# A change to a kernel

A Trainium2 kernel in raw Bass. Each change is traced through the code before it is run; then its result is given, and at the end why.

## The inputs

From the reference program:

~~~python
D_MODEL = 1024
BATCH = 1
SEQ = 512
DEPTH = 1
DEC_BATCH = 8
DEC_SEQ = 1
PAST_LEN = 1024
PAGE_SIZE = 128
LRU_WIDTH = D_MODEL
LRU_BLOCKS = 16
LRU_BLOCK = LRU_WIDTH // LRU_BLOCKS
CONV_W = 4
LRU_C = 8.0
N_HEADS = 16
N_KV = 4
GROUP = N_HEADS // N_KV
HEAD_DIM = 64
WINDOW = 128
NEG_INF = -1e30
N_GROUPS = 4
EXPERTS_PER_GROUP = 8
N_EXPERTS = N_GROUPS * EXPERTS_PER_GROUP
TOP_K = 2
EXPERT_FF = D_MODEL // 2
MOE_BLOCK = 128
ALPHA = (2 * DEPTH) ** 0.25
BETA = (8 * DEPTH) ** -0.25
LN_EPS = 1e-5
SPLITS = (LRU_WIDTH, LRU_WIDTH, N_HEADS * HEAD_DIM, N_KV * HEAD_DIM, N_KV * HEAD_DIM, D_MODEL, D_MODEL)
IN_WIDTH = sum(SPLITS)
kernel_name = "hawk_swa_sink_hiermoe_deepnorm_step"
~~~

The reference program's inputs, by name, type and shape:

~~~text
x_prompt: float32 [1, 512, 1024]
x_sample: float32 [8, 1, 1024]
cache_k: float32 [8, 128, 4, 64]
cache_v: float32 [8, 128, 4, 64]
state_conv: float32 [8, 3, 1024]
state_lru_h: float32 [8, 1024]
w_in: float32 [1024, 5632]
b_in: float32 [5632]
w_conv: float32 [4, 1024]
b_conv: float32 [1024]
w_rg: float32 [16, 64, 64]
b_rg: float32 [16, 64]
w_ig: float32 [16, 64, 64]
b_ig: float32 [16, 64]
lru_lambda: float32 [1024]
sinks: float32 [16]
w_lru_out: float32 [1024, 1024]
w_attn_out: float32 [1024, 1024]
w_o: float32 [1024, 1024]
ln1_g: float32 [1024]
ln1_b: float32 [1024]
w_group: float32 [1024, 4]
b_group: float32 [4]
w_router: float32 [1024, 32]
b_router: float32 [32]
w_gate: float32 [32, 1024, 512]
w_up: float32 [32, 1024, 512]
w_down: float32 [32, 512, 1024]
ln2_g: float32 [1024]
ln2_b: float32 [1024]
~~~

## The kernel

This version passes the check below. Parts that the changes do not touch are left out, as marked.

~~~python
from contextlib import ExitStack
import concourse.bass as bass
from concourse import mybir
F32 = mybir.dt.float32
F32R = mybir.dt.float32r
BF16 = mybir.dt.bfloat16
U32 = mybir.dt.uint32
I32 = mybir.dt.int32
ALU = mybir.AluOpType
ACT = mybir.ActivationFunctionType
AX = mybir.AxisListType
P = 128
D = 1024
KT = D // P
SEQ = 512
NS = 8
T = SEQ + NS
HT = T // 2
TT = 5
ROWS = [P, P, P, P, NS]
CONV = 4
NQ, NKV, GRP, HD, WIN = 16, 4, 4, 64, 128
NB = SEQ // WIN
# ... lines 24 to 33 left out
XPW = 3 + SEQ + NS * CONV
XCW = XPW - 3
XS = SEQ + 3
BODY = 6
# ... lines 38 to 43 stand in the diff
         + [("gl", i) for i in range(4, 8)] + [("lo", i) for i in range(4, 8)]
         + [("ga", i) for i in range(4)] + [("ao", i) for i in range(4)]
         + [("ga", i) for i in range(4, 8)] + [("ao", i) for i in range(4, 8)]
         + [("wo", i) for i in range(8)])
NT = len(TILES)
FIRST = {kind: min(t for t in range(NT) if TILES[t][0] == kind) for kind in dict(TILES)}
W_IN_COL = {"lx": 0, "ly": D, "q": 2 * D, "k": 3 * D, "v": 3 * D + 256, "gl": 3 * D + 512, "ga": 4 * D + 512}
BROW = {"lx": 0, "ly": 8, "q": 16, "k": 24, "v": 26, "gl": 28, "ga": 36}
R_WCONV, R_BCONV, R_BRG, R_BIG, R_LAM, NVEC = 44, 76, 84, 92, 100, 108
LAST = {"lx": "act", "k": "act", "v": "act", "q": "act", "ly": "act", "gl": "act", "ga": "act",
        "lo": "dve", "ao": "dve", "wo": "act"}
AFTER = {}
def _place(t, *steps):
# ... lines 57 to 77 stand in the diff
    STEPS += AFTER.get(_t, [])
def build(nc, A, O):
    ctx = ExitStack()
    with ctx:
        base = 16512
        def at(name, shape, dt, off):
            return nc.alloc_sbuf_tensor_at(name, shape, dt, offset=base + off)
        def sem(name):
            return ctx.enter_context(nc.semaphore(name))
        KB2 = T * 4
        oA, oB, oC, oD = 0, 33280, 67328, 102144
        oE, oF, oG, oH, oI, oJ = 126720, 139136, 147456, 172032, 188416, 204800
# ... lines 90 to 92 left out
        attH = at("attH", [P, 8, T], F32R, oB)
        vT = at("vT", [P, 2, T], F32, oB + 6 * KB2)
        gT = at("gT", [P, 8, XCW], F32, oB + 8 * KB2)
        attL = at("attL", [P, 8, T], F32R, oB + 8 * KB2)
# ... lines 97 to 102 left out
        vec = at("vec", [NVEC, P], F32, oC + 4096 * 5)
        st = at("st", [32, D], F32, oC + 4096 * 6)
        xp = at("xp", [P, 8, XPW], F32, oD)
# ... lines 106 to 111 left out
        vtok = at("vtok", [P, NB, 256], F32, oE + 4 * KB2)
# ... lines 113 to 115 left out
        oc = at("oc", [XPW - SEQ, D], F32, oF)
        qz = at("qz", [P, 16, 32], F32, oF)
# ... lines 118 to 125 stand in the diff
        kwin = at("kwin", [P, 256], F32, oI + 12288)
        snew = at("snew", [NS, 512], F32, oI + 13312)
# ... lines 128 to 135 stand in the diff
        colh = at("colh", [P, 16], F32, oJ + 1984)
        sk8 = at("sk8", [P, NQ], F32, oJ + 2048)
# ... lines 138 to 141 left out
        lam = at("lam", [P, 4, 8], F32, oJ + 2496)
# ... lines 143 to 212 left out
        pair = [ctx.enter_context(nc.psum_tensor(f"ps{n}", [P, 2, 512], F32)) for n in range(4)]
        flat = [p[:, :, :].rearrange("p a b -> p (a b)") for p in pair]
        bank = [pair[n // 2][:, n % 2, :] for n in range(8)]
# ... lines 216 to 219 left out
        s_vec, s_st, s_wg, s_snk, s_snr = sem("vec_loaded"), sem("state_loaded"), sem("gate_w_loaded"), sem("sinks_loaded"), sem("row_sinks_loaded")
# ... lines 221 to 225 left out
        s_vT, s_col = sem("vectors_transposed"), sem("vectors_in_columns")
        s_stT, s_stc = sem("states_transposed"), sem("states_placed")
        s_cf = sem("decay_ready")
        s_lamE = sem("lambda_exp")
        s_lam = sem("lambda_ready")
        s_hi, s_lo = sem("w_hi"), sem("w_lo")
        s_proj = sem("tile_projected")
        s_eva, s_evd = sem("tile_read_by_act"), sem("tile_read_by_dve")
        s_cv = sem("conv_done")
        s_gate = sem("gates_projected")
        s_sig = sem("gates_activated")
# ... lines 237 to 242 left out
        s_ocT, s_ocv, s_ohT, s_ohv = sem("conv_state_T"), sem("conv_state"), sem("h_T"), sem("h_state")
        s_kv_out = sem("kv_stored")
        s_oc_out, s_oh_out = sem("conv_stored"), sem("h_stored")
        s_copy = sem("cache_copied")
        s_ck, s_cv_ld = sem("cache_k_loaded"), sem("cache_v_loaded")
        s_sc, s_ttr, s_nm = sem("scores"), sem("scores_masked"), sem("neg_max")
        s_ex, s_nrm = sem("exps"), sem("probs")
        s_tr, s_pa, s_pd = sem("probs_T"), sem("probs_T_by_act"), sem("probs_T_by_dve")
        s_pv, s_atth, s_attl = sem("attended"), sem("att_hi"), sem("att_lo")
        s_skT, s_ska, s_skd = sem("cache_T"), sem("cache_T_act"), sem("cache_T_dve")
        s_qz, s_ss, s_sm, s_se, s_sn = sem("sample_q"), sem("sample_scores"), sem("sample_max"), sem("sample_exp"), sem("sample_probs")
        s_spT, s_spc, s_spv, s_sah, s_sal = sem("sample_pT"), sem("sample_pT_copied"), sem("sample_pv"), sem("sample_att_hi"), sem("sample_att_lo")
# ... lines 255 to 275 left out
        s_z2, s_sd2, s_y2, s_y3 = sem("ln2_stats"), sem("ln2_root"), sem("ln2_scaled"), sem("y_ready")
        s_yo = [sem(f"y_stored{n}") for n in range(2)]
# ... lines 278 to 284 stand in the diff
        def emptied(t):
# ... lines 286 to 301 stand in the diff
            return ap[:, SEQ + 3:XCW + 3:CONV] if False else ap[:, XS:XCW:CONV]
        NUNIT = len(_UNITS)
        def uses(i, c, r):
# ... lines 305 to 325 stand in the diff
            w_ao = A["w_attn_out"].rearrange("(P a h c) n -> P a c h n", P=2, a=2, h=4)
            w_o = A["w_o"].rearrange("(k p) n -> p k n", p=P)
            def half_chunk(hc):
# ... lines 329 to 340 stand in the diff
                            sp.dma_start(dst[a * HD:(a + 1) * HD, 4 * p2:4 * p2 + 4, :],
                                         w_ao[p2, a, :, :, i * P:i * P + 256]).then_inc(s, 16)
                else:
# ... lines 344 to 353 stand in the diff
                blocks = src.rearrange("(k a) i j -> a i k j", a=2)
                for a in range(2):
                    sp.dma_start(dst[a * HD:(a + 1) * HD, :, a * HD:(a + 1) * HD], blocks[a, :, :, :]).then_inc(s_wg, 16)
            sp.dma_start(sk8[:, :], A["sinks"].rearrange("(a n) -> a n", a=1).to_broadcast([P, NQ])).then_inc(s_snk, 16)
            def chunk(c, e, j):
                n = 3 * j + c
                if c < 2:
                    src = A["w_gate" if c == 0 else "w_up"][bass.ds(e, 1), :, :]
                    src = src.rearrange("e (h p j) f -> p (e h) (j f)", h=2, p=P)
                    dst = slot[n][:, :, :].rearrange("p (h j) f -> p h (j f)", h=2)
                else:
                    src = A["w_down"][bass.ds(e, 1), :, :].rearrange("e (p j) d -> p (e j d)", p=P)
                    dst = slot[n][:, :, :].rearrange("p a b -> p (a b)")
                sp.dma_start(dst, src).then_inc(s_wx[n], 16)
            for hc in range(2, NT // 2):
                half_chunk(hc)
                if hc == 30:
                    sp.wait_ge(s_proj, 56)
                    chunk(0, 0, 0)
                    chunk(1, 0, 0)
                if hc == 32:
                    sp.wait_ge(s_proj, 60)
                    chunk(2, 0, 0)
                    chunk(0, 1, 1)
            sp.wait_ge(s_pv, NUNIT)
            for dst, src in ((lnG, A["ln1_g"]), (lnB, A["ln1_b"])):
                sp.dma_start(dst[:, :], src.rearrange("(a n) -> a n", a=1).to_broadcast([P, D])).then_inc(s_ln, 16)
            sp.wait_ge(s_rec, 8)
            sp.dma_start(wr[:, :, 0:NG], A["w_group"].rearrange("(k p) n -> p k n", p=P)).then_inc(s_ln, 16)
            sp.dma_start(wr[:, :, NG:], A["w_router"].rearrange("(k p) n -> p k n", p=P)).then_inc(s_ln, 16)
            sp.dma_start(rb[:, 0:NG], A["b_group"].rearrange("(a n) -> a n", a=1).to_broadcast([P, NG])).then_inc(s_ln, 16)
            sp.dma_start(rb[:, NG:], A["b_router"].rearrange("(a n) -> a n", a=1).to_broadcast([P, NE])).then_inc(s_ln, 16)
# ... lines 386 to 441 left out
            for n in range(TT):
# ... lines 443 to 446 left out
                dst = O["y_prompt"][0, n * P:(n + 1) * P, :] if n < 4 else O["y_sample"][:, 0, :]
# ... lines 448 to 615 left out
        def _(pe):
            mm = nc.tensor.matmul
            def passes(out_of, hi, lo, rhs_h, rhs_l):
                last = None
                for k in range(KT):
                    for n, (w, x) in enumerate(((hi, rhs_h), (hi, rhs_l), (lo, rhs_h))):
                        for a in range(2):
                            last = mm(out_of[:, a, 0:HT], w[:, k, :], x[:, k, a * HT:(a + 1) * HT],
                                      start=(k == 0 and n == 0), stop=(k == KT - 1 and n == 2))
                return last
            pe.wait_ge(s_cst, 3)
            for n in range(TT):
                r = ROWS[n]
                pe.wait_ge(s_x[n], 16)
                if n >= 2:
                    pe.wait_ge(s_xl, n - 1)
# ... lines 632 to 644 stand in the diff
                if t == 0:
                    pe.wait_ge(s_xl, TT)
                if kind == "lo" and i == 0:
                    pe.wait_ge(s_rec, 8)
                if kind == "ao" and i == 0:
                    pe.wait_ge(s_attl, NUNIT)
# ... lines 651 to 653 left out
                    pe.wait_ge(s_mg, 8)
                pe.wait_ge(s_hi, t + 1)
# ... lines 656 to 662 stand in the diff
                    pe.wait_ge(s_stc, 2)
                    pe.wait_ge(s_col, 1)
                else:
                    pe.wait_ge(s_sig, 3 * i - 1)
# ... lines 667 to 672 left out
            def kv():
                pe.wait_ge(s_sig, 3 * 7 + 2)
                pe.wait_ge(*emptied(11))
# ... lines 676 to 683 left out
            def conv_state():
                pe.wait_ge(s_kvd, 2)
                for k in range(KT):
                    last = nc.tensor.transpose(flat[2][0:XPW - SEQ, k * P:(k + 1) * P], xp[:, k, SEQ:XPW], ident[:, :])
# ... lines 688 to 708 stand in the diff
                for h in range(GRP):
                    last = mm(pair[2][:, h // 2, (h % 2) * 256 + lo:(h % 2) * 256 + 256], qT[:, 4 * p2 + h, n * P:(n + 1) * P],
                              kz[:, p2, par, (n - 1) * P + lo:(n + 1) * P], start=True, stop=True)
                last.then_inc(s_sc, 1)
            def probs_t(u, par):
                p2, n = _UNITS[u]
                pe.wait_ge(s_nrm, 4 * (2 * u + par + 1))
                m = 2 * u + par
                if m == 0:
                    pe.wait_ge(s_kva, 1)
# ... lines 719 to 724 stand in the diff
                for kt in range(2):
                    if n == 0 and kt == 0:
                        continue
                    for h in range(GRP):
                        to = 6 + (kt if n else h // 2)
                        last = nc.tensor.transpose(bank[to][:, h * P:(h + 1) * P], sS[par][:, h, kt * P:(kt + 1) * P], ident[:, :])
# ... lines 731 to 749 stand in the diff
                    pe.wait_ge(s_skd, 1)
                for b in range(4 * r, 4 * r + 4):
                    for p2 in range(2):
                        last = nc.tensor.transpose(bank[6 + p2][:, (b % 4) * P:(b % 4 + 1) * P], cK[:, b, p2 * P:(p2 + 1) * P], ident[:, :])
                last.then_inc(s_skT, 1)
            def sample_scores():
# ... lines 756 to 758 left out
                pe.wait_ge(s_ohv, 2)
                for m in range(16):
                    last = mm(bank[4][32 * (m % 4):32 * (m % 4) + 32, (m // 4) * P:(m // 4 + 1) * P], qz[:, m, :],
                              kS[:, m % 2, m // 2, :], start=True, stop=True)
# ... lines 763 to 771 stand in the diff
                pe.wait_ge(s_cv_ld, 32)
                for m in range(16):
                    last = mm(bank[6][:, m * 8:(m + 1) * 8], cV[:, m // 2, (m % 2) * P:(m % 2 + 1) * P],
                              pTs[:, m // 4, 32 * (m % 4):32 * (m % 4) + 8], start=True, stop=True)
                last.then_inc(s_spv, 1)
            for step in STEPS:
                what, args = step[0], step[1:]
# ... lines 779 to 918 left out
                    pe.wait_ge(s_ov["h"], i + 1)
                    product_down(bank[5], hT[0], slot[2], s_ov["y"])
# ... lines 921 to 938 stand in the diff
                both = ps[:, :, 0:HT]
                if LAST[kind] == "act":
                    act.wait_ge(s_proj, t + 1)
                if kind in BROW:
                    bias = col[:, BROW[kind] + i:BROW[kind] + i + 1]
                if kind == "lx":
# ... lines 945 to 949 left out
                    sc.activation(xp[:, i, 3 + SEQ + 3:XPW:CONV], ps[:, 1, SEQ - HT:HT], ACT.Identity, bias=bias).then_inc(s_eva, 1)
                elif kind == "k":
# ... lines 952 to 956 left out
                    lo = SEQ - P - HT
                    sc.activation(kl[:, i, :], ps[:, 1, lo:HT], ACT.Identity, bias=bias).then_inc(s_eva, 1)
# ... lines 959 to 964 left out
                elif kind == "ly":
# ... lines 966 to 970 left out
                    sc.activation(y2[:, :], y2[:, :], ACT.Tanh, scale=0.7978845608028654).then_inc(s_yt, 1)
                elif kind in ("gl", "ga"):
# ... lines 973 to 975 left out
                    if kind == "gl" and i == 4:
                        act.wait_ge(*emptied(FIRST["lo"] + 3))
                    if kind == "ga" and i == 0:
                        act.wait_ge(*emptied(FIRST["ga"] - 1))
# ... lines 980 to 982 left out
                    sc.activation(halves(sg[:, i % 4, :]), both, ACT.Tanh, bias=b2, scale=0.5).then_inc(s_eva, 1)
                elif kind == "wo":
                    if i == 0:
                        act.wait_ge(s_mg, 8)
                    sc.activation(halves(mixT[:, i, :]), both, ACT.Copy, scale=0.5).then_inc(s_eva, 1)
            def gate(i):
# ... lines 989 to 993 left out
                sc.activation(aL[:, i, :].rearrange("p (a b) -> p a b", a=2), pair[2][:, :, 0:XCW // 2], ACT.Sigmoid,
                              bias=col[:, R_BRG + i:R_BRG + i + 1]).then_inc(s_sig, 1)
                sc.activation(si[i % 2][:, :].rearrange("p (a b) -> p a b", a=2), pair[3][:, :, 0:XCW // 2], ACT.Sigmoid,
# ... lines 997 to 1005 stand in the diff
                    act.wait_ge(s_om, 2 * (i + 1))
                    sc.activation(hL[:, i, :], hL[:, i, :], ACT.Sqrt).then_inc(s_rt, 1)
            def kv():
                act.wait_ge(s_kvT, 1)
                sc.activation(vtok[:, :, :].rearrange("p n c -> p (n c)"), flat[3], ACT.Copy).then_inc(s_kva, 1)
            def exps(u, par):
                p2, n = _UNITS[u]
                lo = 0 if n else P
                m = 2 * u + par
                act.wait_ge(s_nm, 2 * m + 2)
                for h in range(GRP):
                    sc.activation(sS[par][:, h, lo:256], sS[par][:, h, lo:256], ACT.Exp, bias=nm[:, par, h:h + 1],
                                  accum_out=dn[:, par, h:h + 1]).then_inc(s_ex, 1)
                sc.activation(es[:, par, :], es[:, par, :], ACT.Exp).then_inc(s_ex, 1)
            def probs_t(u, par):
                p2, n = _UNITS[u]
# ... lines 1022 to 1027 stand in the diff
                    sc.activation(pT[:, par, 1, 0:256], bank[6][:, 0:256], ACT.Copy).then_inc(s_pa, 1)
# ... lines 1029 to 1035 stand in the diff
                sc.activation(kS[:, 0, 4 * r:4 * r + 4, :], bank[6].rearrange("p (b w) -> p b w", b=4), ACT.Copy).then_inc(s_ska, 1)
            def sample_exps():
                act.wait_ge(s_sm, 7)
# ... lines 1039 to 1041 left out
                sc.activation(smx[:, 2, :], smx[:, 2, :], ACT.Exp).then_inc(s_se, 1)
            def sample_att():
                act.wait_ge(s_spv, 1)
                o = bank[6][:, 0:P].rearrange("p (b P a h) -> p P a h b", b=NS, P=2, a=2)
                for a in range(2):
                    half = slice(a * HD, (a + 1) * HD)
# ... lines 1048 to 1070 stand in the diff
                elif what == "tr":
                    probs_t(*args)
                elif what == "pv":
                    attend(*args)
# ... lines 1075 to 1083 left out
            def x1_t(n):
# ... lines 1085 to 1088 left out
                sc.activation(x1T[n % 2][:, :, 0:r], flat[2].rearrange("p (k c) -> p k c", k=KT)[:, :, 0:r], ACT.Copy).then_inc(s_x1c, 1)
# ... lines 1090 to 1097 left out
            sc.activation(g20[0][:, :, :], g20[0][:, :, :], ACT.Exp).then_inc(s_re, 1)
            act.wait_ge(s_rd, 2)
            sc.activation(w5[3][:, :], w5[3][:, :], ACT.Exp).then_inc(s_re, 1)
# ... lines 1101 to 1133 left out
            with act.If(n_over > 0):
                with act.Fori(0, NOV) as i:
                    act.wait_ge(s_ov["free"], i + 1)
                    act.wait_ge(s_ov["gu"], i + 1)
                    sc.activation(gu[0][:, :], bank[1], ACT.Copy).then_inc(s_ov["ge"], 1)
# ... lines 1139 to 1141 left out
                    sc.activation(ys[0][:, :], bank[5], ACT.Copy, scale=tabW[:, bass.ds(i + NE, 1)]).then_inc(s_ov["ye"], 1)
# ... lines 1143 to 1146 left out
        def _(dve):
            v = nc.vector
            dc = [0]
            def mark(ins):
                dc[0] += 1
                ins.then_inc(d_c, 1)
                return dc[0]
            def link(ins):
                dve.wait_ge(d_c, mark(ins))
            def split_x(n):
                r = ROWS[n]
# ... lines 1158 to 1164 stand in the diff
            dve.wait_ge(s_cst, 4)
            link(v.tensor_scalar(colh[:, :], col[:, 28:44], 0.5, None, ALU.mult))
            la = col[:, R_LAM:R_LAM + 8]
            link(v.tensor_scalar(lam[:, 2, :], la, -1.0, None, ALU.mult))
# ... lines 1169 to 1182 stand in the diff
            link(v.reciprocal(s_, s_))
            link(v.tensor_tensor(s_, s_, z_, ALU.mult))
# ... lines 1185 to 1189 left out
            link(v.tensor_tensor(p_, p_, s_, ALU.mult))
            link(v.tensor_scalar(lam[:, 2, :], lam[:, 2, :], 0.0, None, ALU.max))
# ... lines 1192 to 1202 stand in the diff
                    dve.wait_ge(s_stc, 2)
                if i >= 2:
# ... lines 1205 to 1209 left out
                for j in range(1, CONV):
                    r = R_WCONV + 8 * j + i
                    ins = v.scalar_tensor_tensor(out=x[:, :], in0=xp[:, i, j:j + XCW], scalar=col[:, r:r + 1], in1=x[:, :],
                                                 op0=ALU.mult, op1=ALU.add)
                    if j < CONV - 1:
                        link(ins)
                ins.then_inc(s_cv, 1)
            def gated(i):
# ... lines 1218 to 1225 stand in the diff
                    v.tensor_tensor(a2[:, :], aL[:, i, :], aL[:, i, :], ALU.mult).then_inc(s_om, 1)
# ... lines 1227 to 1234 stand in the diff
                    v.tensor_tensor_scan(hL[:, i, 0:SEQ], aL[:, i, 0:SEQ], gT[:, i, 0:SEQ], 0.0, ALU.mult, ALU.add).then_inc(s_h, 1)
                    link(v.tensor_tensor(h0[:, i, :], h0[:, i, :], sample_cols(aL[:, i, :]), ALU.mult))
                    v.tensor_tensor(hL[:, i, SEQ:T], h0[:, i, :], sample_cols(gT[:, i, :]), ALU.add).then_inc(s_h, 1)
            def kv():
# ... lines 1239 to 1241 left out
            def conv_state():
                dve.wait_ge(s_ocT, 1)
                for n in range(2):
                    v.tensor_copy(oc[:, n * 512:(n + 1) * 512], pair[2][0:XPW - SEQ, n, :]).then_inc(s_ocv, 1)
            def h_state():
                dve.wait_ge(s_ohT, 1)
                for n in range(2):
                    v.tensor_copy(oh[:, n * 512:(n + 1) * 512], pair[2][0:NS + 1, n, :]).then_inc(s_ohv, 1)
            def masked(u, par):
                p2, n = _UNITS[u]
                lo = 0 if n else P
                m = 2 * u + par
                dve.wait_ge(s_sc, m + 1)
# ... lines 1255 to 1264 stand in the diff
                for h in range(GRP):
                    head = (2 * p2 + par) * GRP + h
                    v.tensor_tensor_reduce(out=sS[par][:, h, lo:256], in0=pair[2][:, h // 2, (h % 2) * 256 + lo:(h % 2) * 256 + 256],
                                           in1=mask[:, lo:256], scale=HD ** -0.5, scalar=sk8[:, head:head + 1],
                                           op0=ALU.add, op1=ALU.max, accum_out=mx[:, par, h:h + 1]).then_inc(s_ttr, 1)
                dve.wait_ge(s_ttr, 4 * (m + 1))
                v.tensor_scalar(nm[:, par, :], mx[:, par, :], -1.0, None, ALU.mult).then_inc(s_nm, 1)
                g = (2 * p2 + par) * GRP
                v.tensor_tensor(es[:, par, :], sk8[:, g:g + GRP], mx[:, par, :], ALU.subtract).then_inc(s_nm, 1)
            def normal(u, par):
                p2, n = _UNITS[u]
                lo = 0 if n else P
                m = 2 * u + par
                dve.wait_ge(s_ex, 5 * (m + 1))
                link(v.tensor_tensor(dn[:, par, :], dn[:, par, :], es[:, par, :], ALU.add))
                link(v.reciprocal(dn[:, par, :], dn[:, par, :]))
                for h in range(GRP):
                    v.tensor_scalar(sS[par][:, h, lo:256], sS[par][:, h, lo:256], dn[:, par, h:h + 1], None, ALU.mult).then_inc(s_nrm, 1)
# ... lines 1283 to 1290 stand in the diff
                    v.tensor_copy(pT[:, par, 1, 256:512], bank[7][:, 256:512]).then_inc(s_pd, 1)
            def attend(u):
                p2, n = _UNITS[u]
# ... lines 1294 to 1300 stand in the diff
                v.tensor_copy(kS[:, 1, 4 * r:4 * r + 4, :], bank[7].rearrange("p (b w) -> p b w", b=4)).then_inc(s_skd, 1)
                if r == 1:
                    dve.wait_ge(s_ska, 2)
                    dve.wait_ge(s_skd, 2)
                    for p2 in range(2):
                        for a in range(2):
                            half = slice(a * HD, (a + 1) * HD)
                            v.tensor_copy(kS[half, p2, :, 0], kz[half, p2, a, SEQ:T]).then_inc(s_skd, 1)
                    dve.wait_ge(s_qz, 1)
                    dve.wait_ge(*emptied(FIRST["q"] + 7))
                    q4 = qz[:, :, :].rearrange("p (b P) (z a h) -> p P z a h b", P=2, a=2, h=4)
                    for p2 in range(2):
                        for a in range(2):
                            half = slice(a * HD, (a + 1) * HD)
                            v.tensor_copy(q4[half, p2, 0, a, :, :], qT[half, 4 * p2:4 * p2 + 4, SEQ:T]).then_inc(s_qz, 1)
# ... lines 1316 to 1322 stand in the diff
                v.tensor_reduce(smx[:, 0, :], sSm[:, :, :], AX.X, ALU.max).then_inc(s_sm, 1)
                dve.wait_ge(s_sm, 2)
                v.tensor_scalar(smx[:, 0, :], smx[:, 0, :], sks[:, 0:1], None, ALU.max).then_inc(s_sm, 1)
                dve.wait_ge(s_sm, 3)
                v.tensor_scalar(smx[:, 1, :], smx[:, 0, :], -1.0, None, ALU.mult).then_inc(s_sm, 1)
                dve.wait_ge(s_sm, 4)
                v.tensor_scalar(smx[:, 2, :], smx[:, 1, :], sks[:, 0:1], None, ALU.add).then_inc(s_sm, 1)
                link(v.tensor_copy(smx[:, 3, :], smx[:, 0, :]))
                v.tensor_copy(mx[:, 0, :], smx[:, 0, :]).then_inc(s_sm, 1)
                v.tensor_copy(mx[:, 1, :], smx[:, 0, :]).then_inc(s_sm, 1)
            def sample_normal():
                dve.wait_ge(s_se, 5)
                link(v.tensor_tensor(smx[:, 3, :], smx[:, 3, :], smx[:, 2, :], ALU.add))
                link(v.reciprocal(smx[:, 3, :], smx[:, 3, :]))
# ... lines 1337 to 1343 stand in the diff
                for a in range(2):
                    half = slice(a * HD, (a + 1) * HD)
                    for p2 in range(2):
                        ins = v.tensor_tensor(attL[half, 4 * p2:4 * p2 + 4, SEQ:T], o[half, p2, a, :, :],
                                              attH[half, 4 * p2:4 * p2 + 4, SEQ:T].bitcast(F32), ALU.subtract)
                    ins.then_inc(s_sal, 1)
            def read_tile(t):
                kind, i = TILES[t]
                if kind == "ly":
                    dve.wait_ge(*emptied(t))
# ... lines 1354 to 1362 left out
                    v.tensor_tensor(recL[:, i, 0:T], yb[:, :], recH[:, i, 0:T].bitcast(F32), ALU.subtract).then_inc(s_rec, 1)
                elif kind == "lo":
                    dve.wait_ge(s_proj, t + 1)
                    dve.wait_ge(*emptied(FIRST["gl"] + i if i < 4 else FIRST["gl"] + 8 + i - 4))
                    if i == 0:
                        dve.wait_ge(s_spv, 1)
                    v.scalar_tensor_tensor(out=halves(m1[:, i, :]), in0=halves(sg[:, i % 4, :]), scalar=1.0,
                                           in1=pair[t % 2][:, :, 0:HT], op0=ALU.add, op1=ALU.mult).then_inc(s_evd, 1)
                elif kind == "ao":
                    dve.wait_ge(s_proj, t + 1)
                    dve.wait_ge(*emptied(FIRST["ga"] + i if i < 4 else FIRST["ga"] + 8 + i - 4))
                    v.scalar_tensor_tensor(out=halves(sg[:, i % 4, :]), in0=halves(sg[:, i % 4, :]), scalar=1.0,
                                           in1=pair[t % 2][:, :, 0:HT], op0=ALU.add, op1=ALU.mult).then_inc(s_evd, 1)
                    dve.wait_ge(*emptied(t))
# ... lines 1377 to 1404 stand in the diff
                    h_state()
                elif what == "sc":
                    masked(*args)
# ... lines 1408 to 1430 left out
            def stats1(n):
# ... lines 1432 to 1434 left out
                if n == 0:
                    dve.wait_ge(s_proj, NT)
# ... lines 1437 to 1604 left out
_INS = ["x_prompt", "x_sample", "cache_k", "cache_v", "state_conv", "state_lru_h", "w_in", "b_in", "w_conv", "b_conv",
# ... lines 1606 to 1612 left out
def kernel(**inputs):
# ... lines 1614 to 1618 left out
    ins = {name: nc.dram_tensor("in_" + name, arrays["in_" + name].shape, F32, kind="ExternalInput").ap() for name in _INS}
# ... lines 1620 to 1623 left out
~~~

## The check

Each version is built for the chip and then run in the instruction-level simulator with its race detector on. The run must end, and the outputs must be finite and agree with the reference within bounds. A version can fail by a data race, a semaphore race, a deadlock, NaN or inf, wrong values, a read of memory that it has not written, or a refusal by the build. The simulator fills memory that was never written with NaN and refuses most reads of bytes that still belong to an earlier tile.

## Change 1, to the kernel above

~~~diff
--- before.py
+++ after.py
@@ -38,6 +38,7 @@
 E_LOOP, E_TAIL = 4, 28
 RING = 9
 SLOT = 16384
+AHEAD = 3
 TILES = ([("lx", i) for i in range(8)] + [("k", i) for i in range(2)] + [("v", i) for i in range(2)]
          + [("q", i) for i in range(8)] + [("ly", i) for i in range(8)]
          + [("gl", i) for i in range(4)] + [("lo", i) for i in range(4)]
@@ -57,21 +58,26 @@
     AFTER.setdefault(t, []).extend(steps)
 for _i in range(8):
     _place(_i + 1, ("gate", _i))
-_place(11, ("kv",), ("oc",))
+_place(9, ("exp", 0))
+_place(10, ("exp", 4), ("sq", 0))
+_place(11, ("sq", 4))
+_place(12, ("root",), ("kv",))
+_place(13, ("oc",), ("scan", 0))
+_place(14, ("scan", 4))
 _UNITS = [(p, n) for p in range(2) for n in range(NB)]
-def _unit(u, t):
-    _place(t, ("sc", u, 0))
-    _place(t + 1, ("sc", u, 1), ("nrm", u, 0), ("tr", u, 0))
-    _place(t + 2, ("nrm", u, 1), ("tr", u, 1), ("pv", u))
-_unit(0, 17)
-_place(19, ("oh",))
-_place(20, ("sk", 0), ("sk", 1))
-_place(21, ("ss",))
-_place(22, ("st",), ("sp",))
-for _u in range(1, 8):
-    _unit(_u, 23 + 3 * (_u - 1))
-_place(9, ("lru",))
-_place(14, ("lru_scan",))
+for _u in range(8):
+    _t = 16 if _u == 0 else 21 + 3 * _u
+    _place(_t, ("sc", _u, 0))
+    _place(_t + 1, ("sc", _u, 1), ("nrm", _u, 0))
+    _place(_t + 2, ("nrm", _u, 1), ("tr", _u, 0))
+    _place(_t + 3, ("tr", _u, 1))
+    _place(_t + 4, ("pv", _u))
+_place(20, ("oh",))
+_place(21, ("sk", 0))
+_place(22, ("sk", 1))
+_place(23, ("ss",))
+_place(24, ("st",))
+_place(25, ("sp",))
 STEPS = []
 for _t in range(NT):
     STEPS.append(("tile", _t))
@@ -118,8 +124,8 @@
         oh = at("oh", [NS + 1, D], F32, oF + 4096)
         sg = at("sg", [P, 4, T], F32, oF)
         raw = [at(f"raw{n}", [P, KT, 256], F32, oG + 8192 * n) for n in range(3)]
-        wh = [at(f"wh{n}", [P, KT, P], F32R, oH + 8192 * n) for n in range(2)]
-        wl = [at(f"wl{n}", [P, KT, P], F32R, oH + 8192 * n + 4096) for n in range(2)]
+        rawL = [at(f"rawL{n}", [P, KT, 256], F32R, oG + 8192 * n) for n in range(3)]
+        wh = [at(f"wh{n}", [P, KT, P], F32R, oH + 4096 * n) for n in range(AHEAD + 1)]
         xc = [at(f"xc{n}", [P, XCW], F32, oI + 2176 * n) for n in range(2)]
         si = [at(f"si{n}", [P, XCW], F32, oI + 4352 + 2176 * n) for n in range(2)]
         a2 = at("a2", [P, XCW], F32, oI + 8704)
@@ -128,8 +134,8 @@
         kl = at("kl", [P, 2, P + NS], F32, oI + 10880)
         sS = [at(f"sS{n}", [P, 4, 256], F32, oI + 4096 * n) for n in range(2)]
         pT = at("pT", [P, 2, 2, 512], F32, oI + 8192)
-        sSm = at("sSm", [P, 4, P], F32, oI)
-        pTs = at("pTs", [P, 4, P], F32, oI + 2048)
+        sSm = at("sSm", [P, 4, P], F32, oI + 8192)
+        pTs = at("pTs", [P, 4, P], F32, oI + 10240)
         ident = at("ident", [P, P], F32, oJ)
         mask = at("mask", [P, 256], F32, oJ + 512)
         col = at("col", [P, NVEC], F32, oJ + 1536)
@@ -278,7 +284,7 @@
         d_c, p_c = sem("dve_order"), sem("pool_order")
         block = ctx.enter_context(nc.Block())
         def dmas(hc):
-            return {"q": 2, "ao": 4}.get(TILES[2 * hc][0], 1)
+            return {"q": 4, "ao": 4}.get(TILES[2 * hc][0], 1)
         def raw_full(t):
             hc = t // 2
             return s_raw[hc % 3], 16 * sum(dmas(n) for n in range(hc % 3, hc + 1, 3))
@@ -286,16 +292,10 @@
             who = LAST[TILES[t][0]]
             n = sum(LAST[TILES[m][0]] == who for m in range(t + 1))
             return (s_eva if who == "act" else s_evd), n
-        def wcol(t):
-            kind, i = TILES[t]
-            r = raw[(t // 2) % 3]
-            if kind == "q":
-                return r[:, :, :].rearrange("p k (a m c) -> p k a m c", a=2, m=2)[:, :, :, i % 2, :]
-            return r[:, :, (i % 2) * P:(i % 2 + 1) * P]
-        def wdst(buf, t):
-            if TILES[t][0] == "q":
-                return buf[:, :, :].rearrange("p k (a c) -> p k a c", a=2)
-            return buf[:, :, :]
+        def wcol(t, buf):
+            return buf[(t // 2) % 3][:, :, (t % 2) * P:(t % 2 + 1) * P]
+        def whi(t):
+            return wh[t % (AHEAD + 1)][:, :, :]
         def halves(ap):
             return ap.rearrange("p (a b) -> p a b", a=2)
         def sample_cols(ap):
@@ -305,21 +305,7 @@
             return i * (BODY // r) + c // r + 1
         @block.sync
         def _(sp):
-            b_rows = A["b_in"].rearrange("(r c) -> r c", c=P)
             sp.dma_start(xrow[0][:, :], A["x_prompt"][0, 0:P, :]).then_inc(s_x[0], 16)
-            sp.dma_start(vec[0:16, :], b_rows[0:16, :]).then_inc(s_vec, 16)
-            bq = A["b_in"][2 * D:3 * D].rearrange("(P a h c) -> P a h c", P=2, a=2, h=4)
-            for p2 in range(2):
-                for a in range(2):
-                    sp.dma_start(vec[16 + 4 * p2:20 + 4 * p2, a * HD:(a + 1) * HD], bq[p2, a, :, :]).then_inc(s_vec, 16)
-            sp.dma_start(vec[24:44, :], b_rows[24:44, :]).then_inc(s_vec, 16)
-            sp.dma_start(vec[R_WCONV:R_BCONV, :], A["w_conv"].rearrange("j (k c) -> (j k) c", c=P)).then_inc(s_vec, 16)
-            sp.dma_start(vec[R_BCONV:R_BRG, :], A["b_conv"].rearrange("(k c) -> k c", c=P)).then_inc(s_vec, 16)
-            sp.dma_start(vec[R_BRG:R_BIG, :], A["b_rg"].rearrange("(k a) c -> k (a c)", a=2)).then_inc(s_vec, 16)
-            sp.dma_start(vec[R_BIG:R_LAM, :], A["b_ig"].rearrange("(k a) c -> k (a c)", a=2)).then_inc(s_vec, 16)
-            sp.dma_start(vec[R_LAM:NVEC, :], A["lru_lambda"].rearrange("(k c) -> k c", c=P)).then_inc(s_vec, 16)
-            sp.dma_start(st[0:24, :], A["state_conv"].rearrange("b j d -> (b j) d")).then_inc(s_st, 16)
-            sp.dma_start(st[24:32, :], A["state_lru_h"]).then_inc(s_st, 16)
             w_in = A["w_in"].rearrange("(k p) n -> p k n", p=P)
             w_q = A["w_in"][:, 2 * D:3 * D].rearrange("(k p) (P a m) -> p k P a m", p=P, P=2, a=2)
             w_lo = A["w_lru_out"].rearrange("(k p) n -> p k n", p=P)
@@ -329,12 +315,13 @@
                 kind, i = TILES[2 * hc]
                 dst, s = raw[hc % 3], s_raw[hc % 3]
                 if hc >= 3:
-                    sp.wait_ge(s_hi, 2 * (hc - 3) + 2)
-                    sp.wait_ge(s_lo, 2 * (hc - 3) + 2)
+                    sp.wait_ge(s_proj, 2 * (hc - 3) + 2)
                 if kind == "q":
                     p2, m = i // 4, (i % 4) // 2
                     for a in range(2):
-                        sp.dma_start(dst[:, :, a * P:(a + 1) * P], w_q[:, :, p2, a, m * P:(m + 1) * P]).then_inc(s, 16)
+                        for h in range(2):
+                            sp.dma_start(dst[:, :, h * P + a * HD:h * P + (a + 1) * HD],
+                                         w_q[:, :, p2, a, m * P + h * HD:m * P + (h + 1) * HD]).then_inc(s, 16)
                 elif kind == "ao":
                     for p2 in range(2):
                         for a in range(2):
@@ -344,10 +331,10 @@
                     w = {"lo": w_lo, "wo": w_o}.get(kind, w_in)
                     c = W_IN_COL.get(kind, 0) + i * P
                     sp.dma_start(dst[:, :, :], w[:, :, c:c + 256]).then_inc(s, 16)
-            half_chunk(0)
             for n in range(1, 4):
                 sp.dma_start(xrow[n][:, :], A["x_prompt"][0, n * P:(n + 1) * P, :]).then_inc(s_x[n], 16)
             sp.dma_start(xrow[4][0:NS, :], A["x_sample"][:, 0, :]).then_inc(s_x[4], 16)
+            half_chunk(0)
             half_chunk(1)
             sp.wait_ge(s_cst, 2)
             for dst, src in ((wrg, A["w_rg"]), (wig, A["w_ig"])):
@@ -632,13 +619,12 @@
                 for k in range(KT):
                     last = nc.tensor.transpose(flat[n % 2][:, k * P:k * P + r], xrow[n][0:r, k * P:(k + 1) * P], ident[0:r, 0:r])
                 last.then_inc(s_xT, 1)
-                if n == 0:
-                    pe.wait_ge(s_vec, 16 * 11)
-                    nc.tensor.transpose(bank[4][:, 0:NVEC], vec[:, :], ident[0:NVEC, 0:NVEC]).then_inc(s_vT, 1)
-                    pe.wait_ge(s_st, 32)
-                    for k in range(KT):
-                        last = nc.tensor.transpose(bank[5][:, k * 32:(k + 1) * 32], st[:, k * P:(k + 1) * P], ident[0:32, 0:32])
-                    last.then_inc(s_stT, 1)
+            pe.wait_ge(s_vec, 16 * 11)
+            nc.tensor.transpose(bank[4][:, 0:NVEC], vec[:, :], ident[0:NVEC, 0:NVEC]).then_inc(s_vT, 1)
+            pe.wait_ge(s_st, 32)
+            for k in range(KT):
+                last = nc.tensor.transpose(bank[5][:, k * 32:(k + 1) * 32], st[:, k * P:(k + 1) * P], ident[0:32, 0:32])
+            last.then_inc(s_stT, 1)
             def tile(t):
                 kind, i = TILES[t]
                 rhs_h, rhs_l = {"lo": (recH, recL), "ao": (attH, attL), "wo": (mgH, mgL)}.get(kind, (xTh, xTl))
@@ -656,7 +642,7 @@
                 pe.wait_ge(s_lo, t + 1)
                 if t >= 2:
                     pe.wait_ge(*emptied(t - 2))
-                passes(pair[t % 2], wh[t % 2], wl[t % 2], rhs_h, rhs_l).then_inc(s_proj, 1)
+                passes(pair[t % 2], wh[t % (AHEAD + 1)], wcol(t, rawL), rhs_h, rhs_l).then_inc(s_proj, 1)
             def gate(i):
                 if i == 0:
                     pe.wait_ge(s_wg, 64)
@@ -688,21 +674,22 @@
                 last.then_inc(s_ocT, 1)
             def h_state():
                 pe.wait_ge(s_h, 16)
-                pe.wait_ge(s_atth, 1)
-                pe.wait_ge(s_attl, 1)
+                pe.wait_ge(s_ttr, 8)
                 for k in range(KT):
                     last = nc.tensor.transpose(flat[2][0:NS + 1, k * P:(k + 1) * P], hL[:, k, SEQ - 1:T], ident[:, :])
                 last.then_inc(s_ohT, 1)
             def scores(u, par):
                 p2, n = _UNITS[u]
                 if par == 0:
+                    if n == 0:
+                        pe.wait_ge(*emptied(FIRST["q"] + 4 * p2 + 3))
                     if u == 0:
                         pe.wait_ge(s_ocv, 2)
                     elif u == 1:
                         pe.wait_ge(s_ohv, 2)
+                        pe.wait_ge(s_sm, 1)
                     else:
-                        pe.wait_ge(s_atth, u)
-                        pe.wait_ge(s_attl, u)
+                        pe.wait_ge(s_ttr, 4 * 2 * u)
                 else:
                     pe.wait_ge(s_ttr, 4 * (2 * u + 1))
                 lo = 0 if n else P
@@ -719,6 +706,9 @@
                 elif m == 2:
                     pe.wait_ge(s_sah, 2)
                     pe.wait_ge(s_sal, 2)
+                    pe.wait_ge(s_spc, 1)
+                if u >= 1 and par == 0:
+                    pe.wait_ge(s_attl, u)
                 if m >= 1:
                     pe.wait_ge(s_pa, m)
                     pe.wait_ge(s_pd, m)
@@ -731,19 +721,18 @@
                 last.then_inc(s_tr, 1)
             def attend(u):
                 p2, n = _UNITS[u]
-                pe.wait_ge(s_ttr, 4 * (2 * u + 2))
                 pe.wait_ge(s_pa, 2 * u + 2)
                 pe.wait_ge(s_pd, 2 * u + 2)
                 kts = (1,) if n == 0 else (0, 1)
                 for kt in kts:
                     for par in range(2):
-                        last = mm(bank[4][par * HD:(par + 1) * HD, :], vtok[:, n - 1 + kt, (2 * p2 + par) * HD:(2 * p2 + par + 1) * HD],
+                        last = mm(bank[6][par * HD:(par + 1) * HD, :], vtok[:, n - 1 + kt, (2 * p2 + par) * HD:(2 * p2 + par + 1) * HD],
                                   pT[:, par, kt, :], start=(kt == kts[0]), stop=(kt == 1))
                 last.then_inc(s_pv, 1)
             def cache_t(r):
                 if r == 0:
                     pe.wait_ge(s_ck, 16)
-                    pe.wait_ge(s_pa, 2)
+                    pe.wait_ge(s_attl, 1)
                     pe.wait_ge(s_pd, 2)
                 else:
                     pe.wait_ge(s_ska, 1)
@@ -763,9 +752,8 @@
                 last.then_inc(s_ss, 1)
             def sample_t():
                 pe.wait_ge(s_sn, 4)
-                pe.wait_ge(s_ohv, 2)
                 for m in range(4):
-                    last = nc.tensor.transpose(bank[5][:, m * P:(m + 1) * P], sSm[:, m, :], ident[:, :])
+                    last = nc.tensor.transpose(bank[7][:, m * P:(m + 1) * P], sSm[:, m, :], ident[:, :])
                 last.then_inc(s_spT, 1)
             def sample_pv():
                 pe.wait_ge(s_spc, 1)
@@ -921,18 +909,30 @@
         @block.scalar
         def _(act):
             sc = nc.scalar
+            b_rows = A["b_in"].rearrange("(r c) -> r c", c=P)
+            act.dma_start(vec[0:16, :], b_rows[0:16, :]).then_inc(s_vec, 16)
+            bq = A["b_in"][2 * D:3 * D].rearrange("(P a h c) -> P a h c", P=2, a=2, h=4)
+            for p2 in range(2):
+                for a in range(2):
+                    act.dma_start(vec[16 + 4 * p2:20 + 4 * p2, a * HD:(a + 1) * HD], bq[p2, a, :, :]).then_inc(s_vec, 16)
+            act.dma_start(vec[24:44, :], b_rows[24:44, :]).then_inc(s_vec, 16)
+            act.dma_start(vec[R_WCONV:R_BCONV, :], A["w_conv"].rearrange("j (k c) -> (j k) c", c=P)).then_inc(s_vec, 16)
+            act.dma_start(vec[R_BCONV:R_BRG, :], A["b_conv"].rearrange("(k c) -> k c", c=P)).then_inc(s_vec, 16)
+            act.dma_start(vec[R_BRG:R_BIG, :], A["b_rg"].rearrange("(k a) c -> k (a c)", a=2)).then_inc(s_vec, 16)
+            act.dma_start(vec[R_BIG:R_LAM, :], A["b_ig"].rearrange("(k a) c -> k (a c)", a=2)).then_inc(s_vec, 16)
+            act.dma_start(vec[R_LAM:NVEC, :], A["lru_lambda"].rearrange("(k c) -> k c", c=P)).then_inc(s_vec, 16)
+            act.dma_start(st[0:24, :], A["state_conv"].rearrange("b j d -> (b j) d")).then_inc(s_st, 16)
+            act.dma_start(st[24:32, :], A["state_lru_h"]).then_inc(s_st, 16)
             for n in range(TT):
                 r = ROWS[n]
                 act.wait_ge(s_xT, n + 1)
                 sc.activation(xTh[:, :, n * P:n * P + r], flat[n % 2].rearrange("p (k c) -> p k c", k=KT)[:, :, 0:r],
                               ACT.Copy).then_inc(s_xh, 1)
-            act.wait_ge(s_lam, 1)
-            sc.activation(lam[:, 1, :], lam[:, 0, :], ACT.Exp, scale=-1.0).then_inc(s_lamE, 1)
             def w_hi(t):
                 act.wait_ge(*raw_full(t))
-                if t >= 2:
-                    act.wait_ge(s_proj, t - 1)
-                sc.activation(wdst(wh[t % 2], t), wcol(t), ACT.Copy).then_inc(s_hi, 1)
+                if t > AHEAD:
+                    act.wait_ge(s_proj, t - AHEAD)
+                sc.activation(whi(t), wcol(t, raw), ACT.Copy).then_inc(s_hi, 1)
             def read_tile(t):
                 kind, i = TILES[t]
                 ps = pair[t % 2]
@@ -997,9 +997,9 @@
                               bias=col[:, R_BIG + i:R_BIG + i + 1]).then_inc(s_sig, 1)
                 act.wait_ge(s_sig, 3 * i + 1)
                 sc.activation(hL[:, i, :], aL[:, i, :], ACT.Tanh, scale=ncf[:, i:i + 1]).then_inc(s_sig, 1)
-            def decay():
-                act.wait_ge(s_sig, 24)
-                for i in range(8):
+            def decay(first):
+                for i in range(first, first + 4):
+                    act.wait_ge(s_sig, 3 * (i + 1))
                     sc.activation(aL[:, i, :], aL[:, i, :], ACT.Exp, scale=cf[:, i:i + 1]).then_inc(s_a, 1)
             def root():
                 for i in range(8):
@@ -1022,6 +1022,8 @@
                 act.wait_ge(s_tr, 2 * u + par + 1)
                 if u >= 1:
                     act.wait_ge(s_pv, u)
+                if u == 1:
+                    act.wait_ge(s_spv, 1)
                 if n:
                     sc.activation(pT[:, par, 0, :], bank[6], ACT.Copy).then_inc(s_pa, 1)
                 else:
@@ -1029,7 +1031,7 @@
             def attend(u):
                 p2, n = _UNITS[u]
                 act.wait_ge(s_pv, u + 1)
-                sc.activation(attH[:, 4 * p2:4 * p2 + 4, n * P:(n + 1) * P], bank[4].rearrange("p (h q) -> p h q", h=4),
+                sc.activation(attH[:, 4 * p2:4 * p2 + 4, n * P:(n + 1) * P], bank[6].rearrange("p (h q) -> p h q", h=4),
                               ACT.Copy).then_inc(s_atth, 1)
             def cache_t(r):
                 act.wait_ge(s_skT, r + 1)
@@ -1048,23 +1050,25 @@
                     for p2 in range(2):
                         ins = sc.activation(attH[half, 4 * p2:4 * p2 + 4, SEQ:T], o[half, p2, a, :, :], ACT.Copy)
                     ins.then_inc(s_sah, 1)
-            w_hi(0)
+            for t in range(AHEAD):
+                w_hi(t)
+            act.wait_ge(s_lam, 1)
+            sc.activation(lam[:, 1, :], lam[:, 0, :], ACT.Exp, scale=-1.0).then_inc(s_lamE, 1)
             for step in STEPS:
                 what, args = step[0], step[1:]
                 if what == "tile":
                     t = args[0]
-                    if t + 1 < NT:
-                        w_hi(t + 1)
+                    if t + AHEAD < NT:
+                        w_hi(t + AHEAD)
                     if LAST[TILES[t][0]] == "act":
                         read_tile(t)
                 elif what == "gate":
                     gate(*args)
-                elif what == "lru":
-                    decay()
-                elif what == "lru_scan":
-                    pass
+                elif what == "exp":
+                    decay(*args)
+                elif what == "root":
+                    root()
                 elif what == "kv":
-                    root()
                     kv()
                 elif what == "sc":
                     exps(*args)
@@ -1158,7 +1162,13 @@
                 dve.wait_ge(s_xh, n + 1)
                 v.tensor_tensor(xTl[:, :, n * P:n * P + r], flat[n % 2].rearrange("p (k c) -> p k c", k=KT)[:, :, 0:r],
                                 xTh[:, :, n * P:n * P + r].bitcast(F32), ALU.subtract).then_inc(s_xl, 1)
-            split_x(0)
+            def w_lo(t):
+                dve.wait_ge(s_hi, t + 1)
+                v.tensor_tensor(wcol(t, rawL), wcol(t, raw), whi(t).bitcast(F32), ALU.subtract).then_inc(s_lo, 1)
+            for n in range(TT):
+                split_x(n)
+            for t in range(2):
+                w_lo(t)
             dve.wait_ge(s_vT, 1)
             v.tensor_copy(col[:, :], bank[4][:, 0:NVEC]).then_inc(s_col, 1)
             dve.wait_ge(s_col, 1)
@@ -1169,14 +1179,10 @@
             v.tensor_tensor(lam[:, 0, :], lam[:, 2, :], la, ALU.max).then_inc(s_lam, 1)
             dve.wait_ge(s_stT, 1)
             stp = bank[5][:, 0:256].rearrange("p (k r) -> p k r", k=KT)
-            for b in range(1):
-                for j in range(3):
-                    ins = v.tensor_copy(xp[:, :, 3 + SEQ + j:XPW:CONV], stp[:, :, j:24:3])
+            for j in range(3):
+                ins = v.tensor_copy(xp[:, :, 3 + SEQ + j:XPW:CONV], stp[:, :, j:24:3])
             ins.then_inc(s_stc, 1)
             v.tensor_copy(h0[:, :, :], stp[:, :, 24:32]).then_inc(s_stc, 1)
-            split_x(1)
-            for n in range(2, TT):
-                split_x(n)
             dve.wait_ge(s_lamE, 1)
             z_, s_, q_, p_ = lam[:, 1, :], lam[:, 0, :], lam[:, 3, :], cf[:, :]
             link(v.tensor_scalar(s_, z_, 2.0, None, ALU.add))
@@ -1192,11 +1198,6 @@
             link(v.scalar_tensor_tensor(out=q_, in0=p_, scalar=2.0, in1=lam[:, 2, :], op0=ALU.mult, op1=ALU.add))
             link(v.tensor_scalar(cf[:, :], q_, -8.0, None, ALU.mult))
             v.tensor_scalar(ncf[:, :], q_, 8.0, None, ALU.mult).then_inc(s_cf, 1)
-            def w_lo(t):
-                dve.wait_ge(s_hi, t + 1)
-                if t >= 2:
-                    dve.wait_ge(s_proj, t - 1)
-                v.tensor_tensor(wdst(wl[t % 2], t), wcol(t), wdst(wh[t % 2], t).bitcast(F32), ALU.subtract).then_inc(s_lo, 1)
             def conv(i):
                 dve.wait_ge(*emptied(i))
                 if i == 0:
@@ -1218,8 +1219,8 @@
                 dve.wait_ge(s_cv, i + 1)
                 dve.wait_ge(s_sig, 3 * i + 2)
                 v.tensor_tensor(gT[:, i, :], si[i % 2][:, :], xc[i % 2][:, :], ALU.mult).then_inc(s_gx, 1)
-            def decay():
-                for i in range(8):
+            def square(first):
+                for i in range(first, first + 4):
                     dve.wait_ge(s_a, i + 1)
                     if i:
                         dve.wait_ge(s_om, 2 * i)
@@ -1227,8 +1228,8 @@
                     dve.wait_ge(s_om, 2 * i + 1)
                     v.scalar_tensor_tensor(out=hL[:, i, :], in0=a2[:, :], scalar=1.0, in1=hL[:, i, :],
                                            op0=ALU.add, op1=ALU.mult).then_inc(s_om, 1)
-            def scan():
-                for i in range(8):
+            def scan(first):
+                for i in range(first, first + 4):
                     dve.wait_ge(s_rt, i + 1)
                     dve.wait_ge(s_gx, 8)
                     link(v.tensor_tensor(gT[:, i, :], gT[:, i, :], hL[:, i, :], ALU.mult))
@@ -1255,10 +1256,6 @@
                 if m == 0:
                     dve.wait_ge(s_snk, 16)
                     dve.wait_ge(s_cst, 6)
-                    dve.wait_ge(s_kv_out, 64)
-                    dve.wait_ge(s_cv_ld, 32)
-                if m == 2:
-                    dve.wait_ge(s_spv, 1)
                 if m >= 2:
                     dve.wait_ge(s_tr, m - 1)
                     dve.wait_ge(s_nrm, 4 * (m - 1))
@@ -1283,8 +1280,13 @@
             def probs_t(u, par):
                 p2, n = _UNITS[u]
                 dve.wait_ge(s_tr, 2 * u + par + 1)
-                if u >= 1:
+                if u == 0:
+                    dve.wait_ge(s_kv_out, 64)
+                    dve.wait_ge(s_cv_ld, 32)
+                else:
                     dve.wait_ge(s_pv, u)
+                if u == 1:
+                    dve.wait_ge(s_spv, 1)
                 if n:
                     v.tensor_copy(pT[:, par, 1, :], bank[7]).then_inc(s_pd, 1)
                 else:
@@ -1294,7 +1296,7 @@
                 dve.wait_ge(s_atth, u + 1)
                 if u == 0:
                     dve.wait_ge(s_h, 16)
-                v.tensor_tensor(attL[:, 4 * p2:4 * p2 + 4, n * P:(n + 1) * P], bank[4].rearrange("p (h q) -> p h q", h=4),
+                v.tensor_tensor(attL[:, 4 * p2:4 * p2 + 4, n * P:(n + 1) * P], bank[6].rearrange("p (h q) -> p h q", h=4),
                                 attH[:, 4 * p2:4 * p2 + 4, n * P:(n + 1) * P].bitcast(F32), ALU.subtract).then_inc(s_attl, 1)
             def cache_t(r):
                 dve.wait_ge(s_skT, r + 1)
@@ -1316,7 +1318,7 @@
             def sample_max():
                 dve.wait_ge(s_ss, 1)
                 dve.wait_ge(s_snr, 64)
-                dve.wait_ge(s_tr, 2)
+                dve.wait_ge(s_pv, 1)
                 s4 = bank[4].rearrange("p (m w) -> p m w", m=4)
                 v.tensor_scalar(sSm[:, :, :], s4, HD ** -0.5, None, ALU.mult).then_inc(s_sm, 1)
                 dve.wait_ge(s_sm, 1)
@@ -1337,7 +1339,7 @@
                 for m in range(4):
                     v.tensor_scalar(sSm[:, m, :], sSm[:, m, :], smx[:, 3, m:m + 1], None, ALU.mult).then_inc(s_sn, 1)
                 dve.wait_ge(s_spT, 1)
-                v.tensor_copy(pTs[:, :, :].rearrange("p a b -> p (a b)"), bank[5]).then_inc(s_spc, 1)
+                v.tensor_copy(pTs[:, :, :].rearrange("p a b -> p (a b)"), bank[7]).then_inc(s_spc, 1)
             def sample_att():
                 dve.wait_ge(s_sah, 2)
                 o = bank[6][:, 0:P].rearrange("p (b P a h) -> p P a h b", b=NS, P=2, a=2)
@@ -1377,28 +1379,27 @@
                     link(v.tensor_tensor(sg[:, i % 4, :], sg[:, i % 4, :], m1[:, i, :], ALU.add))
                     link(v.tensor_copy(mgH[:, i, :], sg[:, i % 4, :]))
                     v.tensor_tensor(mgL[:, i, 0:T], sg[:, i % 4, :], mgH[:, i, :].bitcast(F32), ALU.subtract).then_inc(s_mg, 1)
-            w_lo(0)
+            for t in range(2, AHEAD):
+                w_lo(t)
             for step in STEPS:
                 what, args = step[0], step[1:]
                 if what == "tile":
                     t = args[0]
-                    if t + 1 < NT:
-                        w_lo(t + 1)
+                    if t + AHEAD < NT:
+                        w_lo(t + AHEAD)
                     kind, i = TILES[t]
                     if kind == "lx":
                         conv(i)
                     if kind in ("ly", "lo", "ao"):
                         read_tile(t)
-                    if kind == "lo":
-                        pass
                 elif what == "gate":
                     gated(*args)
-                elif what == "lru":
-                    decay()
+                elif what == "sq":
+                    square(*args)
                 elif what == "kv":
                     kv()
-                elif what == "lru_scan":
-                    scan()
+                elif what == "scan":
+                    scan(*args)
                 elif what == "oc":
                     conv_state()
                 elif what == "oh":
~~~

### Trace

1. Hunks in order.
- `AHEAD = 3` is added.
- `_place` schedule: "lru"/"lru_scan" split into exp/sq/root/scan. kv moves to 12, oc to 13. Units span five tiles, unit 0 at 16, unit u at 21+3u. oh 20, sk 21/22, ss 23, st 24, sp 25.
- `rawL` (F32R) aliases `raw` at oG. `wh` becomes 4 slots of 4096 B. `wl` is removed.
- `sSm` moves to oI+8192 and `pTs` to oI+10240.
- `dmas` for q goes from 2 to 4. `wcol(t, buf)` and `whi(t)` are new.
- SP: the vec/st DMAs leave. The raw reload waits on `s_proj` instead of `s_hi`/`s_lo`. The q load is four DMAs. `half_chunk(0)` comes later.
- PE: vec/st transposes follow the x loop. `passes` reads `wh[t % 4]` and `rawL`. New waits in h_state, scores, probs_t and cache_t. attend goes to bank 6 and sample_t to bank 7.
- ACT: issues the vec/st DMAs, runs `w_hi` three ahead, takes `decay(first)`, waits `s_spv` at u=1, and attend reads bank 6.
- DVE: `w_lo` works in place and three ahead. square and scan come in halves. Waits move from masked to probs_t. sample_max waits `s_pv`. Banks 6/7 are read.

2. Tile numbers: lx 0-7, k 8-9, v 10-11, q 12-19, ly 20-27, gl 28-31. Unit 0: sc00 at 16, sc01 and nrm00 at 17, nrm01 and tr00 at 18, tr01 at 19, pv0 at 20. Unit 1: sc at 24 and 25, tr10 at 26. The sample steps are placed after the unit loop, so at 24 the order is `("sc",1,0)`, `("st",)`, and at 25 it is sc11, nrm10, sp.

3. Weight ring. `wh` takes 4 × 4096 = 16384 B = oI − oH. Can w_hi(t) overwrite a slot still read? Slot t%4 last held tile t−4, and `act.wait_ge(s_proj, t - AHEAD)` means tiles 0..t−4 are done. At t=4, `s_proj` ≥ 1 frees slot 0. The DVE read in w_lo(t−4) precedes tile t−4 through `pe.wait_ge(s_lo, t + 1)`. The slot is free.

4. Raw ring. Chunk hc=3 waits `s_proj` ≥ 2, so tiles 0 and 1 have finished reading `rawL`. w_hi(t+3) is issued before read_tile(t). For t odd, hc=(t+3)/2 needs `s_proj` ≥ t−1. For t even it needs ≥ t−2. PE tiles up to t−2 need only `emptied(t-4)`, which ACT issued earlier. No cycle arises. In-place `w_lo` waits `s_hi` ≥ t+1, so the ACT read of those columns is over, and output and input patterns coincide exactly. The q count is 2 × 2 = 4 DMAs, matching `dmas`. Columns `h*P + a*HD` give tile h the head 2m+h for both a, the same layout as before. Whether the build accepts an F32 tensor and an F32R tensor over the same bytes, the Trainium skill does not say.

5. Prologue. vec has 1+4+1+5 = 11 DMAs, matching `16 * 11`, and st has 2, matching 32. DVE w_lo(0) and w_lo(1) need `s_hi` 1 and 2, which ACT gives before `act.wait_ge(s_lam, 1)`. w_hi(2) needs chunk 1, issued without waits. DVE then raises `s_lam`, ACT raises `s_lamE`, and w_lo(2) follows. The chain completes.

6. LRU steps. exp 0 at tile 9 waits `s_sig` 3..12. gate 7 sits after tile 8, so every gate precedes it on ACT. sq 0 and sq 4 give `s_om` 16 by tile 11. root at 12 waits up to 16, and scan 0 and scan 4 at 13 and 14 wait `s_rt`. Every producer comes earlier in STEPS.

7. pair[2] (banks 4, 5). sc00 waits `s_ocv` 2 and `emptied(15)`. oh waits `s_ttr` 8, which covers both masked reads of unit 0. ss waits `s_ohv` 2. sc10 waits `s_sm` 1, the read of bank 4 by sample_max. For u ≥ 2, `s_ttr` ≥ 8u covers all earlier masked calls. Unit 4 sits at tile 33 and waits `emptied(19)`. Each overwrite has its wait.

8. Banks 6 and 7. attend(u) waits `s_pa`/`s_pd` 2u+2, so the transposed probabilities have been copied out. ACT reads bank 6 after `s_pv`, and DVE reads it after `s_atth`, so the two do not collide. tr(u,0) waits `s_attl` u. For u=2 it is at tile 29 and pv1 at 28, so the order holds. cache_t(0) waits `s_attl` 1 and `s_pd` 2. sample_t writes bank 7, whose last reader is the DVE copy in cache_t(1), `s_skd` 2. That copy precedes `dve.wait_ge(s_skd, 2)`, then sample_max, and then `s_sn` 4, on which PE waits. tr10 waits `s_sah`, `s_sal` and `s_spc`. These banks are ordered.

9. The `pT` region is oI+8192..16384, with par 0 kt 0 at 8192..10240 and par 0 kt 1 at 10240..12288. `sSm` and `pTs` are now exactly those two pieces. sample_max writes `sSm` after `s_pv` 1. `pTs` is written later on DVE, also after pv0 has read it. Unit 1 copies wait `s_spv` 1, after sample_pv reads `pTs`. PE raises `s_spv` only after `s_spc`, which follows `s_spT`, so the `sSm` reads are done as well.

10. Which older tensors lie under `pT`? The end of `si[1]` (oI+6528 to 8704), `a2` at oI+8704, `kl` at oI+10880 (2 × 136 × 4 = 1088 B, to 11968), `kwin` at oI+12288 and `snew` at oI+13312. The old code put `dve.wait_ge(s_kv_out, 64)` and `s_cv_ld` in masked(m=0), upstream of everything in unit 0 after sc00, ACT included. They now stand only in DVE probs_t. Does the ACT copy inherit them?

11. ACT probs_t(0,0) waits only `s_tr` ≥ 1 and writes `pT[:, 0, 1, 0:256]`, bytes 10240..11264. That overlaps `kl`. The first `kl` reader would be PE kv. PE tr00 waits `s_kva` 1, ACT kv waits `s_kvT`, and the ACT queue runs kv earlier. If PE is the only reader of `kl`, this is ordered. Those lines (676-683) are left out.

12. ACT probs_t(0,1) writes `pT[:, 1, 1, 0:256]` at 8192+4096+2048 = 14336..15360. `snew` is [8, 512] fp32, 2048 B per partition, at 13312..15360 on partitions 0-7, so they overlap. ACT waits `s_tr` ≥ 2. PE probs_t with m=1 first runs `pe.wait_ge(s_pd, m)`. `s_pd` 1 comes from DVE probs_t(0,0), which executes after `dve.wait_ge(s_kv_out, 64)` and `s_cv_ld` 32. The stores from `snew` have therefore landed before this write. `kwin` at 12288..13312 is par 1 kt 0, first written in unit 1, later still.

13. `sS` at oI..8192 overlays `xc` and `si`. masked(0,0) at tile 16 lost the two waits. The DVE readers of `xc`/`si` (gated) finish before `dve.wait_ge(s_gx, 8)` in scan. The PE gate readers finish before `s_sig` 23, on which PE kv waits. `a2` is last read before `s_om` 16, which ACT root waits on ahead of its `pT` write. masked(2) dropped `s_spv`, which is sound because `sSm`/`pTs` no longer overlay `sS`. It still writes `mx`, which sample_max wrote at tile 23 on the same engine with `s_sm` increments. `s_sc` 3 implies only `s_sm` 1, and `s_sm` 6 and 7 come from the `mx` copies. The DVE waits before masked(1,0) (`s_sc` 3, `s_tr` 1, `s_nrm` 4) do not cover `s_sm` 7. Between them stands read_tile(24), kind ly, starting with `dve.wait_ge(*emptied(24))`. That count comes from ACT read_tile(24), which ACT runs after sample_exps' `act.wait_ge(s_sm, 7)` at tile 23. If sample_exps is dispatched on "ss", this orders the write. If it is dispatched on "st", ACT reaches it after exps(1,0), and this chain does not order the two `mx[:, 0, :]` writes. The dispatch lines are left out.

14. Forecast. No printed line gives a certain fault, the counts agree, and no wait cycle was found. The riskiest new access is the ACT write over `snew`, closed by `pe.wait_ge(s_pd, m)` behind `dve.wait_ge(s_kv_out, 64)` and `s_cv_ld` 32. The remaining risks are the `mx` write in step 13, the `kl` readers in step 11 and the `rawL` alias at build. A pass is expected, with a data race as the likeliest failure otherwise.

Verdict before the run: it passes the check (chance of passing: 57 in 100).

### Result

The version passed the check.

## Why change 1 passed

A near version failed with a data race:

~~~text
RaceCondition: Single-core race (core 0)
READ(qT_51) without proper synchronization with prior op WRITE(qT_51) which is Activation instruction #115, but this READ is only synchronized with Activation instructions through #113.
Prior Instruction I-6140 : ACT Activation wait:S[tile_projected]>=16 out=[dt.float32@qT_51_set+1560:[[4160, 128], [1, 520]]] in=[dt.float32@ps1_set:[[1024, 128], [512, 2], [1, 260]], dt.float32@col_108_set+19:[[108, 128], [1, 1]], 1, 0] func=ActivationFunctionType.Identity  update:S[tile_read_by_act]++1
[cut]
~~~

From that version to this one:

~~~diff
--- before.py
+++ after.py
@@ -682,4 +682,6 @@
                 p2, n = _UNITS[u]
                 if par == 0:
+                    if n == 0:
+                        pe.wait_ge(*emptied(FIRST["q"] + 4 * p2 + 3))
                     if u == 0:
                         pe.wait_ge(s_ocv, 2)
~~~

The weakest place is `scores`, which the change pulls earlier: `_t = 16 if _u == 0` where the earlier kernel had `_unit(0, 17)`. For u=0 the matmuls read `qT[:, 4 * p2 + h, n * P:(n + 1) * P]`, slices 0 to 3 of `qT`, written by ACT in read_tile of q tiles 12 to 15. Of the `emptied` counts, PE waits in `tile(t)` only `emptied(t - 2)`. At tile 16 that is `emptied(14)`; at the old tile 17 it was `emptied(15)`, which covered the same reads before.

The added `pe.wait_ge(*emptied(FIRST["q"] + 4 * p2 + 3))` is `emptied(15)` for u=0, `tile_read_by_act` ≥ 16. The near version lacks it. Its message names the writer I-6140: it waits `tile_projected>=16` (t=15), reads `ps1` (15 % 2), takes bias `col` +19 (16 + 3) and writes `qT` +1560 (3 × 520, slice 3, which holds heads 3 and 7 in its two partition halves). The reader is cut from the message; the two versions differ only in this wait, and the `scores` matmul of unit 0 is the printed read of `qT[:, 3, :]` that has only `emptied(14)` behind it. That fits #113 against #115, since ACT issues `w_hi(18)` between read_tile(14) and read_tile(15).

The rule comes from the Trainium skill, "Trainium Architecture — The Big Picture": engines are ordered only by semaphores, so the read needs a wait that covers the write of `qT`. Without it a chip could read a stale `qT[:, 3, :]` (not run). For u=4, at tile 33, `emptied(19)` is already long met.

The trace in hindsight. One clause of step 4 is false: `emptied(t-4)` comes from DVE, not ACT, for lo and ao tiles, and PE tiles also wait on `s_hi` and `s_lo`; its conclusion that no cycle arises held in the run. Step 7 listed `emptied(15)` and `emptied(19)` with the right values but filed them under overwrites of pair[2]; the wait guards the read of `qT`, which no step traced, and step 14 ranked the ACT write over `snew` as the riskiest access instead. That write is closed as step 12 says, by `pe.wait_ge(s_pd, m)` behind `dve.wait_ge(s_kv_out, 64)` and `s_cv_ld` 32.

Steps 11 and 13 rested on left-out lines (the readers of `kl`, the dispatch of `sample_exps`), and step 12 assumed that `s_kv_out` or `s_cv_ld` covers the readers of `snew`. The pass shows that the build accepts the `rawL` alias and that the race detector flags neither `kl` nor `mx`; chip behaviour is not run.

To carry over. When a step moves earlier in a hand-placed schedule, list every tensor it reads and recompute the lagged waits (here `emptied(t - 2)`) at the new position, since a producer that the old position covered by accident may need its own wait.
